# A change to a kernel

A Trainium2 kernel in raw Bass. Each change is traced through the code before it is run; then its result is given, and at the end why.

## The inputs

From the reference program:

~~~python
D_MODEL = 1024
BATCH = 1
SEQ = 1024
DEPTH = 2
DEC_BATCH = 8
DEC_SEQ = 1
PAST_LEN = 4096
PAGE_SIZE = 128
N_A_LAYERS = DEPTH // 2
N_B_LAYERS = DEPTH - N_A_LAYERS
HEAD_DIM = 64
A_GROUPS = ((128, 1), (512, 4), (2048, 16))
N_GROUPS = len(A_GROUPS)
A_HEADS = D_MODEL // (2 * HEAD_DIM)
B_HEADS = D_MODEL // HEAD_DIM
B_KV_HEADS = 2
B_WINDOW = 128
D_FF = 2816
CONV_W = 3
ROPE_THETA = 10000.0
EPS = 1e-6
BLOCK = 128
kernel_name = "yoco_dilated_swa_sink_convffn_step"
_drawn_inputs = setup_inputs
def setup_inputs(seed: int = 0) -> dict:
    key = jax.random.key(seed)
    ks = iter(jax.random.split(key, 40))
    def nrm(shape, scale):
        return scale * jax.random.normal(next(ks), shape, jnp.float32)
    def gain(shape):
        return 1.0 + 0.05 * jax.random.normal(next(ks), shape, jnp.float32)
    def a_cache(window):
        return nrm((N_A_LAYERS, DEC_BATCH, 2, min(window, PAST_LEN), A_HEADS, HEAD_DIM), 1.0)
    tap_bias = (jnp.arange(CONV_W) == CONV_W - 1).astype(jnp.float32)[None, :, None]
    return {
        "x_prompt": nrm((BATCH, SEQ, D_MODEL), 1.0),
        "x_sample": nrm((DEC_BATCH, DEC_SEQ, D_MODEL), 1.0),
        "cache_a_kv_w128": a_cache(A_GROUPS[0][0]),
        "cache_a_kv_w512": a_cache(A_GROUPS[1][0]),
        "cache_a_kv_w2048": a_cache(A_GROUPS[2][0]),
        "cache_b_kv": nrm((DEC_BATCH, 2, min(B_WINDOW, PAST_LEN), B_KV_HEADS, HEAD_DIM), 1.0),
        "state_ffn_conv": nrm((DEPTH, DEC_BATCH, CONV_W - 1, 2 * D_FF), 1.0),
        "attn_norm_g": gain((DEPTH, D_MODEL)),
        "ffn_norm_g": gain((DEPTH, D_MODEL)),
        "a_w_in": nrm((N_A_LAYERS, D_MODEL, 3 * N_GROUPS * A_HEADS * HEAD_DIM), D_MODEL ** -0.5),
        "a_q_norm_g": gain((N_A_LAYERS, N_GROUPS, HEAD_DIM)),
        "a_k_norm_g": gain((N_A_LAYERS, N_GROUPS, HEAD_DIM)),
        "a_w_out": nrm((N_A_LAYERS, A_HEADS * HEAD_DIM, D_MODEL), (A_HEADS * HEAD_DIM) ** -0.5),
        "b_kv_norm_g": gain((D_MODEL,)),
        "b_w_kv": nrm((D_MODEL, 2 * B_KV_HEADS * HEAD_DIM), D_MODEL ** -0.5),
        "b_k_norm_g": gain((HEAD_DIM,)),
        "b_w_q": nrm((N_B_LAYERS, D_MODEL, B_HEADS * HEAD_DIM), D_MODEL ** -0.5),
        "b_q_norm_g": gain((N_B_LAYERS, HEAD_DIM)),
        "b_sinks": nrm((N_B_LAYERS, B_HEADS), 1.0),
        "b_w_out": nrm((N_B_LAYERS, B_HEADS * HEAD_DIM, D_MODEL), (B_HEADS * HEAD_DIM) ** -0.5),
        "ffn_w_up": nrm((DEPTH, D_MODEL, 2 * D_FF), D_MODEL ** -0.5),
        "ffn_conv_w": nrm((DEPTH, CONV_W, 2 * D_FF), 0.3) + tap_bias,
        "ffn_conv_b": nrm((DEPTH, 2 * D_FF), 0.02),
        "ffn_w_down": nrm((DEPTH, D_FF, D_MODEL), D_FF ** -0.5),
    }
def setup_inputs(seed=0):
    import zlib
    import numpy as np
    out = dict(_drawn_inputs(seed))
    spreads = {}
    factors = {'a_q_norm_g': 7.068, 'b_q_norm_g': 8.0, 'b_sinks': 7.785}
    for name, (base, spread) in spreads.items():
        noise = np.random.default_rng([zlib.crc32(name.encode()), seed]).standard_normal(out[name].shape)
        drawn = base * np.exp(spread * noise) if base else spread * noise
        out[name] = __import__('jax').numpy.asarray(drawn.astype(out[name].dtype))
    for name, factor in factors.items():
        out[name] = (out[name] * factor).astype(out[name].dtype)
    return out
~~~

## The kernel

This version passes the check below. Parts that the changes do not touch are left out, as marked.

~~~python
from contextlib import ExitStack
import numpy as np
import concourse.bass as bass
from concourse import mybir
F32 = mybir.dt.float32
F32R = mybir.dt.float32r
BF16 = mybir.dt.bfloat16
ALU = mybir.AluOpType
ACT = mybir.ActivationFunctionType
AX_X = mybir.AxisListType.X
P = 128
D = 1024
KC = D // P
SEQ = 1024
NS = 8
# ... lines 16 to 23 left out
NG = len(GROUPS)
# ... lines 25 to 32 left out
NTILE = SEQ // P
U_QKV = RING
U_AOUT = U_QKV + A_CHUNKS
# ... lines 36 to 56 left out
        half = m % HD < HD // 2
# ... lines 58 to 82 left out
def build(nc, a, outs):
    with ExitStack() as ctx:
# ... lines 85 to 100 left out
        sel_rows = sb("sel_rows", [P, NTILE, P])
# ... lines 102 to 112 left out
        ARENA = 10824
# ... lines 114 to 116 left out
        sel = sel_rows[0:16]
# ... lines 118 to 132 left out
        const_set = sem("const_set")
# ... lines 134 to 194 left out
        class Dilated:
            def __init__(self):
# ... lines 197 to 207 left out
                self.out_dve = sem("a_out_dve")
                self.pv = sem("a_pv")
# ... lines 210 to 221 left out
        DA = Dilated()
        class Window:
            def __init__(self):
# ... lines 225 to 242 left out
                self.pv = sem("b_pv")
# ... lines 244 to 270 left out
        def load(sp, src, u0, m=0, i=0):
            slot, u, _ = unit_at(u0, m, i)
# ... lines 273 to 286 left out
        def split_lo(pool, u0, m=0, i=0):
            slot, u, _ = unit_at(u0, m, i)
# ... lines 289 to 291 left out
        def scaled_units_pool(pool, u0, u1):
            for u in range(u0, u1):
                slot, _, use = unit_at(u)
# ... lines 295 to 363 left out
        last_slot = sel.rearrange("p t n -> p (t n)")
# ... lines 365 to 403 left out
        def conv_tables_sp(sp):
            sp.wait_ge(const_set, CONSTS_SET)
# ... lines 406 to 490 left out
        def conv_tables_pe(pe, n):
            l, part = divmod(n, 3)
# ... lines 493 to 499 left out
            if part == 0:
# ... lines 501 to 503 left out
            else:
                if n >= 2:
                    pe.wait_ge(tab_set, n)
                for s in range(4):
                    q = 4 * (part - 1) + s
# ... lines 509 to 541 left out
        def row_stats_act(act, g):
            done = 5 * g
            if g == 0:
                act.wait_ge(const_set, 1)
# ... lines 546 to 577 left out
        def rows_in_dve(v):
            v.memset(eps[:], EPS).then_inc(const_set, 1)
            v.memset(head_rows, 1.0).then_inc(once, 1)
            wait_row_turned(v, ("gains", 0, 0))
            v.tensor_copy(norm_g[:].rearrange("p n k -> p (n k)"), row_bank(("gains", 0, 0))[:, 0:5 * KC]) \
                .then_inc(gains_set, 1)
            for c in range(4):
                raw_rows_dve(v, 0, c)
            for t in range(3):
                scale_rows(v, t)
            for c in range(KC):
                normed_rows_dve(v, 0, c)
            for t in (4, 5):
                scale_rows(v, t)
            for c in range(4, KC):
                raw_rows_dve(v, 0, c)
            wait_row_turned(v, ("heads", 0, 0))
            v.tensor_copy(head_g[:], row_bank(("heads", 0, 0))[:, 0:46]).then_inc(gains_set, 1)
            v.tensor_copy(head_ops[:].rearrange("p a n -> p (a n)"), op_stage).then_inc(const_set, 1)
            v.wait_ge(n_stat, 17)
            v.tensor_scalar(last_slot[0:NS], x_stage[8][0:NS], row_r[0:NS, 8:9], None, ALU.mult).then_inc(x_last, 1)
            for g in (1, 2):
                for c in range(KC):
                    normed_rows_dve(v, g, c)
            for g in (1, 2):
                for c in range(KC):
                    raw_rows_dve(v, g, c)
        def conv_tables_dve(v, n):
            l, part = divmod(n, 3)
            if n == 1:
                v.wait_ge(ZA.rows, 16 * NG)
                v.wait_ge(ZA.out, 16 * NG)
            v.wait_ge(tab_turned, n + 1)
            if part == 0:
                v.tensor_copy(cw[:, l, :, :], aux[:, 0, 0:8 * FC].rearrange("p (t c) -> p t c", t=4)).then_inc(tab_set, 1)
            else:
                v.tensor_copy(st_T[:, l, 4 * part - 4:4 * part, :],
                              aux[:, 1, 0:16 * FC].rearrange("p (s c) -> p s c", s=4)) \
                    .then_inc(tab_set, 1)
# ... lines 617 to 622 stand in the diff
                    .then_inc(const_set, 1)
            v.memset(top[:], 3e38).then_inc(const_set, 1)
            v.tensor_scalar(neg_sink[:], neg_sink[:], -1.0, None, ALU.mult).then_inc(const_set, 1)
            v.wait_ge(gains_set, 2)
            v.tensor_scalar(sink_col[:], sink_col[:], 1.0 / SCALE, None, ALU.mult).then_inc(const_set, 1)
        CONSTS_SET = 8
        XF = 3
        xf_n = carve(7 * T, *[T] * XF)[1:]
        def wait_normed(eng, n, k):
            eng.wait_ge((n_lo, n_lo_odd)[k % 2], (ROWS_HI, 0)[k % 2] + KC // 2 * STAT[n] + k // 2 + 1)
        def norm_lo(eng, n, k):
            eng.wait_ge(n_hi, ROWS_HI + 8 * STAT[n] + k + 1)
            eng.tensor_tensor(xl[:, k, :], xf_n[k % XF], xh[:, k, :].bitcast(F32), ALU.subtract) \
                .then_inc((n_lo, n_lo_odd)[k % 2], 1)
        def norm_pool(pool, n):
            for k in range(1, KC, 2):
                norm_lo(pool, n, k)
        sq_n0, sq_n1, sq_sum = carve(7000, T, T, T)[1:]
        sq_n = [sq_n0, sq_n1]
        STAT = {1: 0, 2: 1, 4: 2}
        def square_act(act, n, k, ready):
            ready(act)
            if k > 1:
                act.wait_ge(n_add, 7 * STAT[n] + k - 2)
            act.activation(sq_sum if k == 0 else sq_n[k % 2], hT[:, AOUT_ORDER[k] if n == 1 else k, :], ACT.Square) \
                .then_inc(n_sq, 1)
        def square_dve(v, n, k):
            v.wait_ge(n_sq, 8 * STAT[n] + k + 1)
            if k:
                v.wait_ge(n_add, 7 * STAT[n] + k - 1)
                v.tensor_tensor(sq_sum, sq_sum, sq_n[k % 2], ALU.add).then_inc(n_add, 1)
        def norm_act(act, n):
            act.wait_ge(n_mm, STAT[n] + 1)
            act.activation(thirds(rinv[:]), acc_set(n in LATE), ACT.Ln, bias=eps[:], scale=1.0 / D).then_inc(n_stat, 1)
            act.wait_ge(n_stat, stat_count(n, 1))
            act.activation(rinv[:], rinv[:], ACT.Exp, scale=-0.5).then_inc(n_stat, 1)
            for k in range(KC if n not in LATE else 0):
                act.wait_ge(n_x, NTILE + k + 1)
                act.copy(xh[:, k, :], xf_n[k % XF]).then_inc(n_hi, 1)
        def norm_pe(pe, n):
            pe.wait_ge(n_add, 7 * STAT[n] + 7)
            for t in range(NT):
                mm = pe.matmul(acc_set(n in LATE)[:, t, :], ones, sq_sum[:, TH * t:TH * t + TH], start=True, stop=True)
            mm.then_inc(n_mm, 1)
        def norm_dve(v, n):
            v.wait_ge(n_stat, stat_count(n, 2))
            for k in range(KC):
# ... lines 670 to 695 left out
        def proj_main(pe, c, k, u0, m, i, t):
            slot, u, _ = unit_at(u0, m, i)
# ... lines 698 to 706 left out
        def proj_aux(pe, c, q, t):
            for bank, m, hi, lo, n, used, ready in (
# ... lines 709 to 712 left out
                pe.matmul(aux[:, bank, 0:TH], m, third(hi, t), start=True, stop=False)
                pe.matmul(aux[:, bank, 0:TH], m, third(lo, t), start=False, stop=True) \
                    .then_inc(ready, 1)
        def proj_evac(act, c, k, u0, m, i, t, gain):
            _, u, _ = unit_at(u0, m, i)
# ... lines 718 to 926 left out
        def out_main(pe, n, banks, u0, half, kcs, parts, done):
            slot, u, _ = unit_at(u0)
# ... lines 929 to 941 left out
        def aout_part_pe(pe, n, banks, j0, j1, first, last):
            slot, u, _ = unit_at(U_AOUT + n // 2)
# ... lines 944 to 1065 left out
        def up_pe(pe, unit, k, by_third=False):
            slot, u, _ = unit_at(*unit)
# ... lines 1068 to 1131 left out
        def ffn_pe(pe, l):
            u0 = [U_FFN0, U_FFN1][l]
            pe.wait_ge(lo_ready, u0 + 1)
            *_, mm = normed_product(pe, u0 % RING, 1 + 3 * l)
# ... lines 1136 to 1371 left out
            sp.wait_ge(tail_set, 2 * l + 2)
            sp.dma_start(outs["ffn_conv_prompt"][l, 0].rearrange("t (c f) -> (t c) f", f=P),
                         tail_sb[0:4 * FC, 0:P]).then_inc(tail_out, 16)
            for s in range(NS):
                r = 2 * FC * (s % 2)
                sp.dma_start(outs["ffn_conv_sample"][l, s, 1].rearrange("(c f) -> c f", f=P),
                             tail_sb[r:r + 2 * FC, P * (1 + s // 2):P * (2 + s // 2)]).then_inc(tail_out, 16)
        CROW = A_PAIRS * P
        STEPS_A = NG * NS // 2
        s_k0, s_q0, s_k1, s_q1 = [arena[:, a0:a0 + 1024].rearrange("p (a n) -> p a n", a=2)
                                  for a0 in (T, T + 1032, 5 * T, 5 * T + 1032)]
        s_key, s_mul = [s_k0, s_k1], [s_q0, s_q1]
        s_all = arena[:, T:T + 387]
        s_stc, s_red, s_dg = [arena[:, a0:a0 + n] for a0, n in ((10296, 192), (10488, 8), (10496, 192))]
        s_prod = arena[:, ARENA - 96:ARENA]
        s_sum = arena[:, ARENA - 96:ARENA - 32].rearrange("p (s c h) -> p s c h", c=4, h=2)
        s_of = arena[:, ARENA - 32:ARENA]
        s_vals = [w_raw[:, 0, 0:CROW], w_raw[:, 0, CROW:2 * CROW], w_raw[:, 2, 0:CROW]]
        s_tail = u_tail[:, 3:10, :].rearrange("p a c -> p (a c)")
        s_cols = s_tail[:, 0:24 * NS].rearrange("p (c s) -> p c s", s=NS)
        s_vcols = s_tail[:, 24 * NS:36 * NS].rearrange("p (c s) -> p c s", s=NS)
        s_pT = s_tail[:, 0:192]
        s_state = st_T[:].rearrange("p l s c -> p (l s c)")
        s_qrow = [s_state[32 * g:32 * g + NS, 0:CROW] for g in range(NG)]
        s_krow = [s_state[32 * g:32 * g + NS, CROW:2 * CROW] for g in range(NG)]
        s_keep = sel_rows[:].rearrange("p t n -> p (t n)")
        A_UNITS = 10 * A_PAIRS
        A_GRP = NG * A_PAIRS
        A_FIRST, A_LEN = (0, 4, 8), (4, 4, 2)
        K_JOBS = ((-7, 0, 7, 1), (-2, 1, 4, 4), (2, 2, 0, 4), (4, 2, 4, 4))
        AHEAD = 5
        A_STEPS = A_UNITS + 10
        HALF = SEQ // 2
        a_s, a_pt, a_vt, a_mix, a_st, a_e, a_min, a_stat = carve(
            3 * 1024, 5 * T - 3 * 1024, 2 * 8 * 192, SEQ, 6 * P, 3 * P, P, 2 * 96)
        a_s = a_s.rearrange("p (v h c) -> p v h c", v=3, h=2)
        a_pt = a_pt[:, 0:4 * 512].rearrange("p (s c) -> p s c", s=4)
        a_vt = a_vt.rearrange("p (b t c) -> p b t c", b=2, t=NTILE)
# ... lines 1410 to 1416 stand in the diff
        a_turn = u_tail[0:96, 0:3, :].rearrange("p a c -> p (a c)")[:, 0:P]
        a_og = [rope[:, 0, 0:SEQ], rope[:, 1, 0:SEQ], rinv[:, 0:SEQ]]
        k_stage = [w_raw[:, 1, 0:512], w_raw[:, 1, 512:1024]]
        assert U_AOUT % RING == 0
        def first_a(x):
            return 10 * (x // NG) + A_FIRST[x % NG]
        def last_a(x):
            return first_a(x) + A_LEN[x % NG] - 1
        def group_a(u):
            i, r = divmod(u, 10)
            g = 0 if r < 4 else 1 if r < 8 else 2
            return NG * i + g, r - A_FIRST[g]
        def split_at(x):
            return first_a(x) - (7, 7, 8)[x % NG]
        def splitting(k):
            return [x for x in range(1, A_GRP) if split_at(x) == k]
        def key_jobs_at(k):
            return [4 * i + n for i in range(A_PAIRS) for n in range(4)
                    if k == (10 * i + K_JOBS[n][0] if 10 * i + K_JOBS[n][0] > 0 else (2, 0)[n])]
        def starting(k):
            return [x for x in range(A_GRP) if first_a(x) == k]
        def tiles_a(u):
            x, v = group_a(u)
            g = x % NG
            if g == 0:
                return [(2 * v + e, 2 * v + e, P * (2 * v + e), P * (2 * v + e - 1) if v + e else 0,
                         2 * P * e + (0 if v + e else P), 2 * P if v + e else P) for e in range(2)]
            if g == 1:
                return [(2 * v + e, 4 * e + v, P * (2 * v + e), 2 * P * v, 2 * P * e + (0 if e else P),
                         2 * P if e else P) for e in range(2)]
            return [(4 * v + e, 4 * v + e, P * (4 * v + e), P * (4 * v + e), P * e, P) for e in range(4)]
        def turns_a(u, e):
            x, v = group_a(u)
            g = x % NG
            if g == 2:
                return [(0, 4 * v + 2 * e, 4 * v + 2 * e), (1, 4 * v + 2 * e + 1, 4 * v + 2 * e + 1)]
            t = 2 * v + e
            if g == 0:
                return [(b, t, t - 1 + b) for b in range(0 if t else 1, 2)]
            return [(b, t, t - 1 + b if e else t) for b in range(0 if e else 1, 2)]
        def masked_to(u):
            return sum(2 * len(tiles_a(n)) for n in range(u + 1))
        SUMS_AT = 32
        def sample_jobs_at(k):
# ... lines 1461 to 1468 stand in the diff
            for x in starting(k - 1):
                names += [("v", x, 0), ("v", x, 1)]
            names += [("k", n) for n in key_jobs_at(k)]
            i, r = divmod(k - 10, 10)
            if 0 <= i < A_PAIRS:
                names += [("stat", i)] if r == 1 else []
            if 0 <= k - 2 < A_UNITS:
                names += [("t", k - 2, 0), ("t", k - 2, 1)]
            if 0 <= i < A_PAIRS and 6 <= r < 9:
                names += [("w", i, r - 6, half) for half in range(2)]
            return names + sample_jobs_at(k)
        ON_ACT = {"v": False, "k": False, "stat": True, "w": False, "vr": False, "pv": False, "pn": False}
        order_a, job_a, evacs_a = [], {}, [0, 0]
        for step in range(A_STEPS):
            for name in jobs_at(step):
                on_act = name[2] == 0 if name[0] == "t" else ON_ACT[name[0]]
                evacs_a[on_act] += 1
                job_a[name] = (len(order_a), on_act, evacs_a[on_act])
                order_a.append(name)
        key_order = [name[1] for name in order_a if name[0] == "k"]
        def bank_a(name):
            n, _, _ = job_a[name]
            return acc[:, 4 + n % 2, :]
        def wait_emptied(eng, name):
            _, on_act, count = job_a[name]
            eng.wait_ge(DA.out_act if on_act else DA.out_dve, count)
        def wait_bank_a(pe, name):
            n = job_a[name][0]
            if n >= 2:
                wait_emptied(pe, order_a[n - 2])
            else:
                pe.wait_ge(acc_evac, 3 * CH_B)
        def wait_job(eng, name):
            eng.wait_ge(DA.job, job_a[name][0] + 1)
        def rows_a(x, what):
            g = x % NG
            if g == 0:
# ... lines 1506 to 1564 left out
        def attn_a_sp(sp):
            outs_g = [outs["a_w128_prompt"], outs["a_w512_prompt"], outs["a_w2048_prompt"]]
            for k in range(-AHEAD, A_STEPS):
# ... lines 1568 to 1578 left out
                    sp.dma_start(to[0], a_turn[0:32, :]).then_inc(DA.st_out, 16)
                    for q in range(4):
                        sp.dma_start(to[1].rearrange("a (x r n) -> r a x n", x=2, r=4)[q]
                                     .rearrange("(a y) x n -> a (y x) n", y=4),
                                     a_turn[32 + q:64:4, :].rearrange("p (x n) -> p x n", x=8)).then_inc(DA.st_out, 16)
                    for q in range(4):
                        sp.dma_start(to[2, 8 * q:8 * q + 8].rearrange("b (s n) -> s b n", s=8),
                                     a_turn[64 + 8 * q:72 + 8 * q, :].rearrange("p (b n) -> p b n", b=8)) \
                            .then_inc(DA.st_out, 16)
                    sp.wait_ge(DA.st_out, 16 * 9 * (i + 1))
                    if i:
                        sp.wait_ge(DA.w_step, 7 * i)
                    sp.dma_start(a_st, to.rearrange("g (w p) n -> p g w n", w=2)).then_inc(DA.st_in, 16)
                for x in starting(k - 2):
                    i, g = divmod(x, NG)
                    wait_emptied(sp, ("v", x, 1))
                    for t in range(NTILE):
                        heads = a_vt[:, x % 2, t, :].rearrange("p (a d) -> p a d", d=HD)[:, 0:3:2, :]
                        to = outs_g[g][0, 0, 1].rearrange("t (j h) d -> t j h d", h=2)[:, i]
                        if g == 0 and t == NTILE - 1:
                            sp.dma_start(to, heads).then_inc(DA.v_out[x % 2], 16)
                        elif g == 1 and t % 2:
                            sp.dma_start(to.rearrange("(n r) h d -> r n h d", r=4)[t // 2], heads) \
                                .then_inc(DA.v_out[x % 2], 16)
                        elif g == 2:
                            sp.dma_start(to.rearrange("(n s) h d -> s n h d", s=8)[t], heads) \
                                .then_inc(DA.v_out[x % 2], 16)
                for n in key_jobs_at(k - 1):
                    i, (_, g, t0, cnt) = n // 4, K_JOBS[n % 4]
                    stage = key_order.index(n) % 2
                    wait_emptied(sp, ("k", n))
                    first = t0 - (SEQ - min(GROUPS[g][0], SEQ)) // P
                    to = outs_g[g][0, 0, 0].rearrange("(t p) (j h) d -> p t j (h d)", p=P, j=A_PAIRS)
                    sp.dma_start(to[:, first:first + cnt, i, :],
                                 k_stage[stage][:, 0:P * cnt].rearrange("p (t c) -> p t c", c=P)) \
                        .then_inc(DA.k_out[stage], 16)
                if k == -3:
                    for n in range(2):
# ... lines 1617 to 1623 stand in the diff
                        wait_emptied(sp, ("vr", g))
                        sp.dma_start(out_caches[g][0, :, 1, GROUPS[g][0] - 1].rearrange("s h d -> s (h d)"), s_vrow[g]) \
                            .then_inc(ZA.out, 16)
                if k == 36:
                    wait_job(sp, ("k", 4 * A_PAIRS - 1))
                    sp.wait_ge(DA.kq_lo, 2 * A_GRP)
                    load(sp, wcols(w_aout, 0, 2 * P), U_AOUT)
                    load(sp, wcols(w_aout, 2, 2 * P), U_AOUT + 2)
                if k == 38:
                    for x in range(2):
                        sp.wait_ge(DA.k_out[x], 16 * 2 * A_PAIRS)
                    load(sp, wcols(w_aout, 1, 2 * P), U_AOUT + 1)
                for x in splitting(k + 2):
                    if x > 1:
                        attn_a_loads(sp, x, "k")
                for x in splitting(k + 1):
                    if x > 1:
                        attn_a_loads(sp, x, "q")
                if k >= 0 and k % 10 == 5 and k // 10 < A_PAIRS:
                    copy_piece(sp, 0, k // 10)
        def scores_a_pe(pe, u):
            x, v = group_a(u)
            if v == 0:
                pe.wait_ge(DA.kq_lo, 2 * x + 2)
            if u >= 2:
                pe.wait_ge(DA.masked, masked_to(u - 2))
            else:
                pe.wait_ge(acc_evac, 3 * CH_B - (2 if u else 3))
            (qh, ql), (kh, kl) = rows_a(x, "q"), rows_a(x, "k")
            for _, _, qc, kc, c, w in tiles_a(u):
                for n, (q, key) in enumerate(((qh, kh), (ql, kh), (qh, kl))):
                    for h in range(2):
                        rows = slice(HD * h, HD * h + HD)
                        mm = pe.matmul(acc[:, 2 * (u % 2) + h, c:c + w], q[rows, qc:qc + P], key[rows, kc:kc + w],
                                       start=n == 0, stop=n == 2)
            mm.then_inc(DA.scored, 1)
        def value_rows_pe(pe, x):
            landed_a(pe, x, "v")
            for half in range(2):
                wait_bank_a(pe, ("v", x, half))
                for e in range(4):
                    mm = pe.transpose(bank_a(("v", x, half))[:, P * e:P * e + P],
                                      tile_tokens(raw_a(x, "v"), x % NG, 4 * half + e), ident)
                mm.then_inc(DA.job, 1)
        def key_rows_pe(pe, n):
            _, g, t0, cnt = K_JOBS[n % 4]
            x = NG * (n // 4) + g
            landed_a(pe, x, "k")
            wait_bank_a(pe, ("k", n))
            for e in range(cnt):
                mm = pe.transpose(bank_a(("k", n))[:, P * e:P * e + P],
                                  raw_a(x, "k")[:, P * (t0 + e):P * (t0 + e) + P], ident)
            mm.then_inc(DA.job, 1)
        def stats_pe(pe, i):
            pe.wait_ge(DA.exped, masked_to(10 * i + 9))
            pe.wait_ge(DA.masked, masked_to(10 * i + 9))
            wait_bank_a(pe, ("stat", i))
            pe.transpose(bank_a(("stat", i))[0:96, 0:P], a_stat[:, i % 2, :], ident).then_inc(DA.job, 1)
        def weights_pe(pe, i, g):
            pe.wait_ge(DA.w_step, 7 * (i + 1))
            for half in range(2):
# ... lines 1685 to 1691 stand in the diff
            pe.wait_ge(DA.exped, masked_to(u - 1) + (e + 1) * len(tiles_a(u)))
            for h in range(2):
                for b, _, _ in turns_a(u, e):
                    mm = pe.transpose(bank_a(("t", u, e))[:, 2 * P * h + P * b:2 * P * h + P * b + P],
                                      a_s[:, u % 3, h, 2 * P * e + P * b:2 * P * e + P * b + P], ident)
            mm.then_inc(DA.job, 1)
        def o_tile(g, tq):
            o = aux[:, :, :].rearrange("p a n -> p (a n)")
            if g == 0:
                return o[:, P * tq:P * tq + P].rearrange("p (n s) -> p s n", s=8)
            if g == 1:
                r, b = divmod(tq, 2)
                return aux[:, b, :].rearrange("p (x n h r) -> p r x h n", x=4, h=2, r=4)[:, r]
            return o[:, P * tq:P * tq + P]
        def values_a_pe(pe, u):
            x, v = group_a(u)
            g = x % NG
            for e in range(2):
                wait_emptied(pe, ("t", u, e))
                if v == 0 and e == 0:
                    wait_emptied(pe, ("v", x, 1))
                if (v, e) == (0, 0):
                    if x:
                        pe.wait_ge(DA.o_act, x)
                    else:
                        pe.wait_ge(DA.cleared, 1)
                        pe.wait_ge(tab_set, 6)
                        pe.wait_ge(ZA.step, 10)
                if (v, e) == ((2, 0), (0, 1), (1, 0))[g] and x:
                    pe.wait_ge(DA.o_dve, x)
                blocks = [(h, b, tq, tk) for b, tq, tk in turns_a(u, e) for h in range(2)]
                for h, b, tq, tk in blocks:
                    mine = [n for n in blocks if n[2] == tq]
                    mm = pe.matmul(o_tile(g, tq), a_vt[:, x % 2, tk, HD * h:HD * h + P],
                                   a_pt[:, 2 * (u % 2) + e, 2 * P * h + P * b:2 * P * h + P * b + P],
                                   start=(h, b, tq, tk) == mine[0], stop=(h, b, tq, tk) == mine[-1],
                                   skip_group_check=True)
                mm.then_inc(DA.pv, 1)
        def sample_job_pe(pe, name):
            wait_bank_a(pe, name)
            bank = bank_a(name)
            if name[0] == "vr":
                pe.wait_ge(ZA.cols, 32)
# ... lines 1735 to 1745 stand in the diff
                                       s_pT[:, 64 * g + 8 * c + n:64 * g + 8 * c + n + 33:32],
                                       start=g == 0, stop=g == NG - 1)
            else:
                wait_emptied(pe, ("vr", NG - 1))
                for c in range(4):
                    for g in range(NG):
                        mm = pe.matmul(bank[:, 16 * c:16 * c + 16].rearrange("p (s h) -> p s h", h=2),
                                       s_vrow[g][:, P * c:P * c + P],
                                       s_D[g].rearrange("p (h c s) -> p c s h", h=2, c=4)[:, c],
                                       start=g == 0, stop=g == NG - 1)
            mm.then_inc(DA.job, 1)
        def sample_job_dve(v_, name):
            wait_job(v_, name)
            bank = bank_a(name)
# ... lines 1760 to 1769 stand in the diff
                                     bank[rows, 0:64].rearrange("p (c s h) -> p c s h", c=4, h=2)[:, :, :, h],
                                     s_sum[rows].rearrange("p s c h -> p c s h")[:, :, :, h], ALU.add) \
                        .then_inc(ZA.step if h == 0 else DA.out_dve, 1)
        def attn_a_pe(pe, k0, k1):
            for k in range(k0, k1):
                for x in starting(k - 1):
                    value_rows_pe(pe, x)
                for n in key_jobs_at(k):
                    key_rows_pe(pe, n)
                i, r = divmod(k - 10, 10)
                if 0 <= i < A_PAIRS and r == 1:
                    stats_pe(pe, i)
                if 0 <= k + 1 < A_UNITS:
                    scores_a_pe(pe, k + 1)
                if 0 <= k - 2 < A_UNITS:
                    turn_a_pe(pe, k - 2, 0)
                    turn_a_pe(pe, k - 2, 1)
                if 0 <= k - 3 < A_UNITS:
                    values_a_pe(pe, k - 3)
                if k == A_STEPS - 7:
                    aout_early_pe(pe, 0)
                    aout_early_pe(pe, 1)
                if 0 <= i < A_PAIRS and 6 <= r < 9:
                    weights_pe(pe, i, r - 6)
                for name in sample_jobs_at(k):
                    sample_job_pe(pe, name)
        def stat_col(i, g, w, h, t):
            n = 32 * g + 16 * w + 8 * h + t
            return a_stat[:, i % 2, n:n + 1]
        def mask_a_dve(v_, u, e):
            x, v = group_a(u)
            i, g = divmod(x, NG)
            if u >= 3:
                wait_job(v_, ("t", u - 3, 1))
            if u % 10 == 0 and i >= 2:
                wait_job(v_, ("stat", i - 2))
            if u == 0:
# ... lines 1807 to 1810 left out
            for _, t, _, _, c, w in tiles[per * e:per * e + per]:
# ... lines 1812 to 1817 left out
        def value_rows_dve(v_, x):
            for half in range(2):
                wait_job(v_, ("v", x, half))
                if x >= 2:
                    v_.wait_ge(DA.pv, 2 * (last_a(x - 2) + 1))
                    v_.wait_ge(DA.v_out[x % 2], 16 * sum((1, 4, 8)[y % NG] for y in range(x % 2, x, 2)))
                v_.tensor_copy(a_vt[:, x % 2, 4 * half:4 * half + 4, :]
                               .rearrange("p t (a b) -> p t a b", b=HD)[:, :, 0:3:2, :],
                               bank_a(("v", x, half)).rearrange("p (t a b) -> p t a b", t=4, a=2)) \
                    .then_inc(DA.out_dve, 1)
# ... lines 1828 to 1840 left out
        def probs_a(eng, copy, u, e, done):
# ... lines 1842 to 1845 left out
            if u >= 2:
                eng.wait_ge(DA.pv, 2 * (u - 2) + e + 1)
# ... lines 1848 to 1859 left out
        def shares_of(eng, i):
# ... lines 1861 to 1864 left out
            eng.tensor_tensor(a_e, n, a_min.unsqueeze(1).to_broadcast([16, NG, P]), ALU.subtract) \
                .then_inc(DA.w_step, 1)
        def shares_act(act, i):
            act.wait_ge(DA.w_step, 7 * i + 3)
            act.activation(a_e, a_e, ACT.Exp, scale=-1.0).then_inc(DA.w_exp, 1)
        def sums_of(eng, i):
            d, s = a_st[:, :, 1, :], 7 * i + 3
            eng.wait_ge(DA.w_exp, 3 * i + 1)
            eng.tensor_tensor(d, d, a_e, ALU.mult).then_inc(DA.w_step, 1)
            eng.wait_ge(DA.w_step, s + 1)
            eng.tensor_tensor(a_min, d[:, 0], d[:, 1], ALU.add).then_inc(DA.w_step, 1)
            eng.wait_ge(DA.w_step, s + 2)
            eng.tensor_tensor(a_min, a_min, d[:, 2], ALU.add).then_inc(DA.w_step, 1)
        def sums_act(act, i):
            act.wait_ge(DA.w_step, 7 * i + 6)
            act.activation(a_min, a_min, ACT.Ln).then_inc(DA.w_exp, 1)
            act.wait_ge(DA.w_exp, 3 * i + 2)
            act.activation(a_min, a_min, ACT.Exp, scale=-1.0).then_inc(DA.w_exp, 1)
        def weights_of(eng, i):
            eng.wait_ge(DA.w_exp, 3 * i + 3)
            eng.tensor_tensor(a_e, a_e, a_min.unsqueeze(1).to_broadcast([16, NG, P]), ALU.mult).then_inc(DA.w_step, 1)
        def weigh_dve(v_, i, g):
            for half in range(2):
                cols = slice(HALF * half, HALF * half + HALF)
                wait_job(v_, ("w", i, g, half))
                v_.wait_ge(DA.o_act, NG * i + g + 1)
                v_.wait_ge(DA.o_dve, NG * i + g + 1)
                if g == 0:
                    v_.wait_ge(DA.o_lo, 2 * i)
                v_.tensor_tensor(a_og[g][:, cols] if g else a_mix[:, cols], a_og[g][:, cols],
                                 bank_a(("w", i, g, half)), ALU.mult).then_inc(DA.out_dve, 1)
        def key_rows_dve(v_, n):
            cnt = K_JOBS[n % 4][3]
            wait_job(v_, ("k", n))
            turn, stage = divmod(key_order.index(n), 2)
            if turn:
                v_.wait_ge(DA.k_out[stage], 16 * turn)
            else:
                v_.wait_ge(lo_ready, U_AOUT - 1)
            v_.tensor_copy(k_stage[stage][:, 0:P * cnt], bank_a(("k", n))[:, 0:P * cnt]).then_inc(DA.out_dve, 1)
        def attn_a_dve(v_, k0, k1):
            for k in range(k0, k1):
                for x in range(A_GRP):
                    if k == last_a(x) + 4:
                        v_.wait_ge(DA.pv, 2 * (last_a(x) + 1))
                        o_evac(v_, v_.tensor_copy, x, 1, DA.o_dve)
# ... lines 1911 to 1916 stand in the diff
                for n in key_jobs_at(k):
                    key_rows_dve(v_, n)
                i, r = divmod(k - 10, 10)
                if k < A_UNITS:
                    mask_a_dve(v_, k, 1)
                if 0 <= k - 2 < A_UNITS:
                    probs_a(v_, v_.tensor_copy, k - 2, 1, DA.out_dve)
                if 0 <= i < A_PAIRS and 6 <= r < 9:
                    weigh_dve(v_, i, r - 6)
                for name in sample_jobs_at(k):
                    sample_job_dve(v_, name)
                if k == SUMS_AT + 3:
                    v_.wait_ge(ZA.act, 2)
                    v_.tensor_tensor(xl[:, 0:4, SEQ:T], s_of.rearrange("p (c s) -> p c s", s=NS),
                                     xh[:, 0:4, SEQ:T].bitcast(F32), ALU.subtract).then_inc(ZA.fin, 1)
                if k == A_STEPS - 7:
                    aout_early_dve(v_, 0)
                if 0 <= i < A_PAIRS and r == 3:
                    shares_dve(v_, i)
                if i == A_PAIRS - 1:
                    if r == 3:
                        shares_of(v_, i)
                    if r == 4:
                        sums_of(v_, i)
                    if r == 5:
                        weights_of(v_, i)
                        aout_early_dve(v_, 1)
                    if r in (7, 8):
                        mix_a(v_, i, r - 6)
                    if r == 9:
                        mixed_lo(v_, i)
        def split_a_act(act, x, what):
            hi, _ = rows_a(x, what)
            landed_a(act, x, what)
            if x >= NG:
                act.wait_ge(DA.scored, last_a(x - NG) + 1)
            elif x:
                act.wait_ge(w_used, U_AOUT)
# ... lines 1955 to 1964 left out
        def exps_a_act(act, u, e):
# ... lines 1966 to 1969 left out
            for n in range(per * e, per * e + per):
                _, t, _, _, c, w = tiles[n]
# ... lines 1972 to 1985 left out
        def attn_a_act(act):
            for k in range(-AHEAD, A_STEPS):
                for x in range(A_GRP):
                    if k == last_a(x) + (4, 4, 3)[x % NG]:
                        act.wait_ge(DA.pv, 2 * (last_a(x) + 1 - (2, 0, 1)[x % NG]))
# ... lines 1991 to 2050 left out
        b_vt, _, b_s, b_pt, b_vrow = carve(2 * 8 * 192, 8, 16 * 260, 4 * 512, SEQ)
# ... lines 2052 to 2083 left out
        def attn_b_sp(sp):
# ... lines 2085 to 2088 left out
            for c in range(B_CHUNKS):
                sp.wait_ge(WB.pv, 8 * c + 1)
# ... lines 2091 to 2156 left out
        def values_b_pe(pe, u):
            c, v, kv = unit_b(u)
            for e in range(2):
# ... lines 2160 to 2168 left out
                mm.then_inc(WB.pv, 1)
# ... lines 2170 to 2234 left out
        def probs_out(eng, copy, u, e, done):
            t = 2 * (u % 4) + e
            eng.wait_ge(WB.turned, 2 * u + e + 1)
            if u >= 2:
                eng.wait_ge(WB.pv, 2 * u + e - 3)
# ... lines 2240 to 2250 left out
        def attn_b_act(act):
            act.wait_ge(WB.cleared, 1)
            value_halves_act(act, 0)
            for k in range(UNITS_B + 5):
                if k == 1:
                    value_halves_act(act, 1)
                if 0 <= k - 4 < UNITS_B and (k - 4) % 2:
                    c, b = divmod((k - 4) // 2, 2)
                    act.wait_ge(WB.pv, 8 * c + 4 * b + 4)
# ... lines 2260 to 2273 left out
                for n in splits_at(k)[0 if k else 2:]:
                    split_b_act(act, n)
        def attn_b_pool(pool):
            split_b_lo(pool, 0)
            split_b_lo(pool, 1)
            pool.wait_ge(chunk_out, 3 * (CH_B + 2 + B_CHUNKS))
            pool.memset(b_vt[:, 0, :, HD:2 * HD], 0.0)
            pool.memset(b_vt[:, 1, :, HD:2 * HD], 0.0).then_inc(WB.cleared, 1)
            pool.wait_ge(WB.kq_lo, 2)
            for u in range(UNITS_B):
                for n in splits_at(u)[0 if u else 2:]:
                    split_b_lo(pool, n)
                pool.wait_ge(WB.recip, u + 1)
                for e in range(2):
                    scale_b(pool, u, e, 1, WB.scaled_p)
        def cache_rows(g, s2, w):
            return caches[g][0, 2 * s2:2 * s2 + 2, w].rearrange("s (n d) h e -> n d s (h e)", d=GROUPS[g][1])[:, 0]
        def sample_cols_sp(sp):
            for n in range(2):
                sp.wait_ge(stored[n], 16 * 12)
            sp.dma_start(s_cols, scratch[0:24, :, SEQ:T].rearrange("c p t -> p c t")).then_inc(ZA.cols, 16)
        def sample_rows_sp(sp):
            sp.wait_ge(ZA.kt, NG)
            for g in range(NG):
                sp.dma_start(sample_q[g], s_qrow[g]).then_inc(ZA.rows, 16)
        def sample_keys_sp(sp, n0):
            if n0 == 0:
                sp.wait_ge(ZA.kt, 2 * NG)
                for g in range(NG):
                    sp.dma_start(out_caches[g][0, :, 0, GROUPS[g][0] - 1].rearrange("s h d -> s (h d)"), s_krow[g]) \
                        .then_inc(ZA.out, 16)
                sp.wait_ge(ZA.rows, 16 * NG)
            else:
                sp.wait_ge(ZA.summed, n0)
            for n in (n0, n0 + 1):
                g, s2 = divmod(n, NS // 2)
                sp.dma_start(s_key[n % 2], cache_rows(g, s2, 0)).then_inc(ZA.cache[n % 2], 16)
                sp.dma_start(s_mul[n % 2], sample_q[g, 2 * s2:2 * s2 + 2, :].unsqueeze(0).to_broadcast([P, 2, CROW])) \
# ... lines 2312 to 2318 stand in the diff
                sp.dma_start(s_vals[g], caches[g][0, n, 1].rearrange("(n d) h e -> n d (h e)", d=GROUPS[g][1])[:, 0]) \
                    .then_inc(ZA.cache[g], 16)
        def sample_a_sp(sp):
            load(sp, wcols(w_aout, 3, 2 * P), U_AOUT + 3)
            sp.wait_ge(DA.o_lo, 2 * A_PAIRS)
            sp.dma_start(rope[:], a["consts"][:, C_COS:C_END].rearrange("p (a t) -> p a t", a=2)) \
                .then_inc(DA.rope_in, 16)
        def sample_rows_pe(pe, n):
            if n == 0:
                pe.wait_ge(ZA.cols, 16)
                pe.wait_ge(ln_done, 3 * Q_B)
                pe.wait_ge(rot_used, 3 * Q_B)
            if n >= 2:
                pe.wait_ge(ZA.kt, n - 1)
            for e in range(4):
                mm = pe.transpose(aux[0:NS, n % 2, P * e:P * e + P], s_cols[:, 4 * n + e, :], ident)
            mm.then_inc(ZA.moved, 1)
        def sample_rows_act(act, n):
            act.wait_ge(ZA.moved, n + 1)
            act.copy((s_qrow + s_krow)[n], aux[0:NS, n % 2, :]).then_inc(ZA.kt, 1)
        def sample_news_dve(v):
            v.wait_ge(ZA.cols, 16)
            v.tensor_tensor(s_prod.rearrange("p (c s) -> p c s", s=NS), s_cols[:, 0:12, :], s_cols[:, 12:24, :],
                            ALU.mult).then_inc(ZA.prep, 1)
        def sample_step_dve(v, n):
            g, s2 = divmod(n, NS // 2)
            to = s_stc.rearrange("p (g h c s) -> p g s c h", g=NG, h=2, s=NS)
            v.wait_ge(ZA.cache[n % 2], 16 * (n // 2 + 1))
            v.wait_ge(ZA.cache[2 + n % 2], 16 * (n // 2 + 1))
            v.tensor_tensor(s_mul[n % 2], s_mul[n % 2], s_key[n % 2], ALU.mult).then_inc(ZA.multiplied, 1)
            v.wait_ge(ZA.multiplied, n + 1)
            for e in range(2):
                ins = v.tensor_reduce(to[:, g, 2 * s2 + e], s_mul[n % 2][:, e].rearrange("p (c h d) -> p c h d", h=2, d=HD),
                                      AX_X, ALU.add)
            ins.then_inc(ZA.summed, 1)
        def sample_scores_pe(pe):
            pe.wait_ge(tab_set, 6)
            pe.wait_ge(ZA.prep, 1)
# ... lines 2357 to 2549 left out
        def _(sp):
# ... lines 2551 to 2579 left out
        def _(pool):
# ... lines 2581 to 2595 left out
        def _(act):
# ... lines 2597 to 2612 left out
        def _(v):
# ... lines 2614 to 2626 left out
        def _(pe):
# ... lines 2628 to 2652 left out
def kernel(**inputs):
# ... lines 2654 to 2666 left out
    return tuple(r.results[0]["out_" + name] for name, _ in OUTPUTS)
~~~

## The check

Each version is built for the chip and then run in the instruction-level simulator with its race detector on. The run must end, and the outputs must be finite and agree with the reference within bounds. A version can fail by a data race, a semaphore race, a deadlock, NaN or inf, wrong values, a read of memory that it has not written, or a refusal by the build. The simulator fills memory that was never written with NaN and refuses most reads of bytes that still belong to an earlier tile.

## Change 1, to the kernel above

~~~diff
--- before.py
+++ after.py
@@ -617,6 +617,7 @@
         def consts_dve(v):
             v.wait_ge(const_in, CONSTS_IN)
             v.tensor_copy(masks[:], mask_stage).then_inc(const_set, 1)
+            v.memset(sel_rows[:], 0.0)
             for h in range(2):
                 v.tensor_copy(sel[:, :, HD * h:HD * h + HD],
                               ident[0:16, 8 * h:8 * h + 8].unsqueeze(2).to_broadcast([16, NTILE, HD])) \
@@ -1410,7 +1411,8 @@
         a_stat = a_stat.rearrange("p (i c) -> p i c", i=2)
         a_new = a_st
         a_st = a_st[0:16, :].rearrange("p (g w n) -> p g w n", g=NG, w=2)
-        a_e = a_e[0:16, :].rearrange("p (g n) -> p g n", g=NG)
+        a_wide = a_e.rearrange("p (g n) -> p g n", g=NG)
+        a_e = a_wide[0:16]
         a_min = a_min[0:16, :]
         s_D = [a_new[32:32 + NS, CROW + 64 * g:CROW + 64 * g + 64] for g in range(NG)]
         s_vrow = [s_keep[32:32 + NS, 0:CROW], s_keep[32:32 + NS, CROW:2 * CROW], a_new[32:32 + NS, 0:CROW]]
@@ -1461,8 +1463,8 @@
             if 5 <= k < 5 + NG:
                 return [("vr", k - 5)]
             n, r = divmod(k - 8, 3)
-            if 0 <= n < NS and r == 0:
-                return [("pv", n)]
+            if 0 <= n < NS and r < 2:
+                return [("pv", n, r)]
             return [("pn",)] if k == SUMS_AT else []
         def jobs_at(k):
             names = []
@@ -1617,7 +1619,7 @@
                         sp.wait_ge(stored[n], 16 * A_CHUNKS // 2)
                     sp.dma_start(s_vcols, scratch[24:A_CHUNKS, :, SEQ:T].rearrange("c p t -> p c t")).then_inc(ZA.cols, 16)
                 for n in range(NS):
-                    if k == (6 + 3 * n if n else -3):
+                    if k == (7 + 3 * n if n else -3):
                         sample_values_sp(sp, n)
                 for g in range(NG):
                     if k == 6 + g:
@@ -1685,7 +1687,7 @@
                 wait_bank_a(pe, ("w", i, g, half))
                 for e in range(4):
                     mm = pe.matmul(bank_a(("w", i, g, half))[:, P * e:P * e + P].rearrange("p (n s) -> p s n", s=8),
-                                   sel[:, 4 * half + e, :], a_e[:, g, :], start=True, stop=True)
+                                   sel_rows[:, 4 * half + e, :], a_wide[:, g, :], start=True, stop=True)
                 mm.then_inc(DA.job, 1)
         def turn_a_pe(pe, u, e):
             wait_bank_a(pe, ("t", u, e))
@@ -1735,11 +1737,11 @@
                 for e in range(4):
                     mm = pe.transpose(bank[0:NS, P * e:P * e + P], s_vcols[:, 4 * name[1] + e, :], ident)
             elif name[0] == "pv":
-                n = name[1]
+                _, n, part = name
                 pe.wait_ge(ZA.step, 10)
                 for g in range(NG):
                     pe.wait_ge(ZA.cache[g], 16 * (STEPS_A // 2 + n + 1))
-                for c in range(4):
+                for c in (2 * part, 2 * part + 1):
                     for g in range(NG):
                         mm = pe.matmul(bank[:, 2 * c:2 * c + 2],
                                        s_vals[g][:, P * c:P * c + P],
@@ -1760,10 +1762,11 @@
             if name[0] == "vr":
                 v_.tensor_copy(s_vrow[name[1]], bank[0:NS, :]).then_inc(DA.out_dve, 1)
             elif name[0] == "pv":
-                v_.tensor_copy(s_sum[:, name[1]], bank[:, 0:8].rearrange("p (c h) -> p c h", h=2)) \
-                    .then_inc(DA.out_dve, 1)
+                c = 2 * name[2]
+                v_.tensor_copy(s_sum[:, name[1], c:c + 2, :],
+                               bank[:, 2 * c:2 * c + 4].rearrange("p (c h) -> p c h", h=2)).then_inc(DA.out_dve, 1)
             else:
-                wait_emptied(v_, ("pv", NS - 1))
+                wait_emptied(v_, ("pv", NS - 1, 1))
                 for h in range(2):
                     rows = slice(HD * h, HD * h + HD)
                     v_.tensor_tensor(s_of[rows].rearrange("p (c s) -> p c s", s=NS),
@@ -1911,6 +1914,7 @@
                 if k < A_UNITS:
                     mask_a_dve(v_, k, 0)
                 if k == 0:
+                    v_.memset(a_wide, 0.0)
                     v_.memset(a_vt[:, :, :, HD:2 * HD].rearrange("p b t c -> p (b t) c"), 0.0).then_inc(DA.cleared, 1)
                 for x in starting(k - 1):
                     value_rows_dve(v_, x)
@@ -2312,7 +2316,7 @@
                     .then_inc(ZA.cache[2 + n % 2], 16)
         def sample_values_sp(sp, n):
             if n:
-                wait_job(sp, ("pv", n - 1))
+                wait_job(sp, ("pv", n - 1, 1))
             else:
                 sp.wait_ge(lo_ready, U_AOUT)
             for g in range(NG):
~~~

### Trace

1. The hunks in order.
 - `consts_dve` gains `v.memset(sel_rows[:], 0.0)` on the Vector queue, without an increment.
 - `a_wide` names all 128 partitions of the `a_e` carve, and `a_e` becomes `a_wide[0:16]`.
 - `sample_jobs_at` yields `("pv", n, r)` for r = 0 and 1.
 - SP loads values n at k = 7+3n instead of 6+3n.
 - `weights_pe` contracts 128 partitions: `sel_rows` against `a_wide`.
 - The PE `pv` job covers two of the four `c` values.
 - The DVE `pv` job copies four columns into `s_sum`, and `pn` waits on the new last name.
 - `attn_a_dve` at k == 0 gains `v_.memset(a_wide, 0.0)`.
 - `sample_values_sp` waits on `("pv", n - 1, 1)`.

2. `const_set` count. `CONSTS_SET = 8`. The increments are eps 1, head_ops 2, masks 3, sel 4 and 5, top 6, neg_sink 7 and sink_col 8. The memset adds none, so the constant stays right.

3. Does the memset of `sel_rows` destroy something live? `last_slot` is a view of `sel`, rows 0 to 7, written in `rows_in_dve` for `x_last`. The two existing copies to `sel[:, :, HD*h:HD*h+HD]` already overwrite all 16 rows and all 128 columns, and no wait stands between the memset and them. Any order that protects the readers of `last_slot` from those copies therefore protects them from the memset too. Rows 32 to 39 become `s_vrow[0]` and `s_vrow[1]` through `s_keep`, written only by the `vr` jobs at k = 5 and 6, later on the same queue.

4. Memset and copy write the same rows on one engine with no semaphore. Is the order safe? The Vector engine page of the Trainium skill says that the next op does not start until the pipe empties, and the stale data it reports is that of a later instruction that reads what the former wrote. The copy reads `ident`, not `sel_rows`, so the final value of rows 0 to 15 is the copy's. The copy's increment comes on a later instruction of that FIFO engine, which covers the memset; `sample_step_dve` likewise increments only on the second of two reduces.

5. Which bytes does `a_wide` own? With T = 1032 (SEQ plus 8 samples) the carve gives:
 - `a_s` 0 to 3072, `a_pt` to 5160, `a_vt` to 8232, `a_mix` to 9256;
 - `a_st` to 10024, `a_e` to 10408, `a_min` to 10536, `a_stat` to 10728.

 `s_stc` is 10296 to 10488, so the last 112 columns of `a_wide` lie on it, in all partitions. `s_dg` is 10496 to 10688. `s_D` (9768 to 9960, rows 32 to 39) and `s_vrow[2]` (9256 to 9768) lie outside `a_wide`, so the zeros do not hit them.

6. Could the k == 0 memset wipe `s_stc` while the sample softmax still needs it? `sample_step_dve` writes `s_stc` on the same queue, and its readers are in left-out lines. On DVE, `mask_a_dve(v_, 0, 0)` comes before the memset, and its `if u == 0:` body is left out. That body or an earlier wait on the Vector queue must already guard sample scratch, because the mask's `stat_col(0, 0, ...)` writes column 10536 onward, inside `s_dg`, and the old memset of `a_vt` (5160 on) lies over `s_k1` and `s_q1`. Whether the same wait covers the last read of `s_stc` is not printed. `s_stc` holds raw scores, an earlier stage than `s_dg` by its name and position, so cover is likely but not proven. This remains the open risk.

7. Are all rows read by the new matmul finite and correct? Rows 16 to 31 and 40 to 127 of `sel_rows` are zero. Rows 32 to 39 hold `s_vrow` values, finite, and meet `a_wide` rows 32 to 39, which are zero. After k = 0 every printed writer of that carve uses `a_e`, rows 0 to 15. The product equals the 16-row one. Both operands are fp32 and start at partition 0, so the form is legal.

8. Orders for those reads. The PE passes `pe.wait_ge(DA.cleared, 1)` in `values_a_pe(0)`; that increment follows the `a_wide` memset on DVE. The first weights are at k = 16, far later. The `vr` copies (k = 5 to 7) increment `out_dve`, and `wait_bank_a` before k = 16 waits for larger `out_dve` counts, so the reads of rows 32 to 39 are ordered. Writers of `a_e` on another engine wait for statistics; `stats_pe` waits `DA.masked` through u = 9, which follows the memset on DVE.

9. The split `pv` jobs. k = 8 gives n=0,r=0; k = 9 gives n=0,r=1; k = 10 nothing; k = 11 and 12 n=1; the last are k = 29 and 30 for n=7. At k = 32, n = 8 fails the range and `SUMS_AT` gives `pn`. All job numbers, banks and evacuation counts come from `order_a`; eight more jobs keep the parity. PE and DVE both run sample jobs last in a step, as `jobs_at` lists them.

10. Shapes. Part 1 writes bank columns 4:6 and 6:8. DVE has c = 2 and reads `bank[:, 4:8]` as [128, 2, 2] into `s_sum[:, n, 2:4, :]`, the same shape. Part 0 uses 0:4 and `0:2`. Each part has one `DA.job` and one `out_dve` increment, which agrees with `ON_ACT` False. No unwritten column is read.

11. Value loads. SP at k = 10 waits for job `("pv", 0, 1)`, issued by PE at k = 9, then loads n = 1 for the PE at k = 11. A middle one, n = 4, is at SP k = 19 after PE k = 18, needed at PE k = 20. The last, n = 7, is at SP k = 28, after k = 27 and before 29. `ZA.cache[g]` had 6 loads from the key steps, so the wait 16*(6+n+1) is reached only by load n, and part 1's equal wait passes at once. Buffers are not refilled until both parts are done.

12. Later reuse of `s_vals`. At SP k = 36 `wait_job(sp, ("k", 4 * A_PAIRS - 1))` names a key job at k = 34, after `pv` at k = 30, so the loads into slots 0 and 2 follow. Can the bank ring stall? A `pv` waits for the job two earlier, and the next step's second job waits for DVE's `pv` copy, which needs only that PE job. Nothing points back.

13. Weighing. The renamed jobs, waits, shapes and contraction close. The riskiest new access is the DVE zeroing of `a_wide` over `s_stc`; the printed support is its place after `mask_a_dve(v_, k, 0)`, whose own `s_dg` overlap requires the sample scratch to be finished. If that did not hold, a race or wrong sample values would be met first. The forecast is a pass.

Verdict before the run: it passes the check (chance of passing: 80 in 100).

### Result

The version failed with a data race.

~~~text
RaceCondition: Single-core race (core 0)
WRITE(sel_rows) without proper synchronization with prior op WRITE(sel_rows) which is DVE instruction #568, but this WRITE is only synchronized with DVE instructions through #563.
Prior Instruction I-5182 : DVE Memset out=[dt.float32@sel_rows_set:[[1024, 128], [1, 1024]]] mode=Const constant=0 
Current Instruction I-5183 : DVE TensorCopy out=[dt.float32@sel_rows_set:[[1024, 16], [128, 8], [1, 64]]] in=[dt.float32@cst_set:[[272, 16], [1, 8], [0, 64]]]  update:S[const_set]++1
~~~

## Trying a fix

The memset that the change added in `consts_dve` is DVE instruction #568, the prior write. The current write is the first `tensor_copy` into `sel`, rows 0 to 15 of the same tensor, and it is ordered only after DVE instructions through #563. Nothing between the two waits, and queue order alone does not count as completion. Step 4 took it as enough.

The repair tried here gives the copy a wait that covers the memset without shifting the `const_set` numbers. `consts_dve` comes after `rows_in_dve` on the Vector queue, so the masks copy brings `const_set` to 3. With the memset in front of that copy, a wait for 3 covers both. The `a_wide` memset needs no such wait: later writers of `a_e` follow `stats_pe`, which waits for `DA.masked`.

~~~diff
--- before.py
+++ after.py
@@ -617,6 +617,7 @@
         def consts_dve(v):
             v.wait_ge(const_in, CONSTS_IN)
+            v.memset(sel_rows[:], 0.0)
             v.tensor_copy(masks[:], mask_stage).then_inc(const_set, 1)
-            v.memset(sel_rows[:], 0.0)
+            v.wait_ge(const_set, 3)
             for h in range(2):
                 v.tensor_copy(sel[:, :, HD * h:HD * h + HD],
~~~

The masks increment now comes from a DVE instruction after the memset, and both `sel` copies wait for it. The wait asks for work already issued on its own queue, so it cannot deadlock; `CONSTS_SET` stays 8. The memset moves up by one instruction only, behind the same `const_in` wait. The remaining risk is the `a_wide` memset over `s_stc`, whose guard is likely in left-out lines and was not reached by the build's message. Chance of passing: 77 in 100.

The patched version passed the check.

The run confirms that a wait for `const_set` 3, raised by a later Vector instruction, orders both `sel` copies after the memset; the patched version was not run on a chip. The patch cures the fault; the `sel` copies now wait for the masks copy too. The forecast's "the build's message" is wrong: the race detector wrote it. That writers of `a_e` follow `stats_pe` rests partly on left-out lines.

## Why change 1 failed

The rule comes from the message: a second Vector write to the same bytes must be ordered after the first through a wait or an explicit drain, and queue order does not supply that. Before the change the two `sel` copies needed no wait between them, because each h writes its own 64 columns, and the masks copy in front of them writes another tensor. The whole-tensor memset is the first write in `consts_dve` that overlaps them. The write through `last_slot` in `rows_in_dve` overlaps them too, but it is among the DVE instructions through #563 with which the message counts the copy as synchronized, and the kernel passed the check with that pair.

The semaphore need not be raised by the memset itself. An increment on a later compute instruction of the same queue covers it, provided that the copy waits for that count.

Harm on a chip is unclear and not run. The Trainium skill's Vector engine page says that the pipe drain is no data-visibility fence, and that an instruction which is not held starts earlier. Its measured faults are reads after writes.

The trace in hindsight. Step 4 went wrong. It met the exact pair and asked whether "Memset and copy write the same rows on one engine with no semaphore", then closed on "the next op does not start until the pipe empties". The same page calls the drain a start-to-start gap and not a visibility fence, and adds that an instruction not held starts earlier; the step dropped both.

The comparison with `sample_step_dve` does not help there. Its single increment shows that a later instruction's increment can cover an earlier one for a waiter, which the patched version uses. But step 4's copy was no waiter, and the two reduces write different places, so they show nothing about overlapping writes. Printed Vector chains do wait on their own engine's semaphore: `square_dve` waits on `n_add` before rewriting `sq_sum`, and `sums_of` waits on `DA.w_step` before rewriting `a_min`. Step 3 had already recorded that no wait stands between memset and copies.

Step 13 ranked the zeroing of `a_wide` as the main risk. The patched version keeps that memset, and its run shows no fault there, though the wait that guards `s_stc` is in lines left out. The carve and the job counts of steps 5, 9 and 11 recount correctly.

To carry over. When two raw Bass instructions on the Vector queue write overlapping bytes, as a memset of a whole tensor and a copy into part of it do, look for an increment on the first, or on a later compute instruction of that queue, and a wait for it before the second, or for an explicit drain between the two; queue order alone does not satisfy the race check.
